# A change to a kernel

A Trainium2 kernel in Tile for eight cores. Each change is traced through the code before it is run; then its result is given, and at the end why.

## The inputs

From the reference program:

~~~python
D_MODEL = 1024
BATCH = 1
SEQ = 1024
DEPTH = 1
DEC_BATCH = 1
DEC_SEQ = 1024
PAST_LEN = 128
N_HEADS_A = 8
HEAD_DIM_A = 64
DILATED_CONFIGS = ((128, 1), (512, 4), (2048, 16))
N_HEADS_B = 8
Q_LORA_RANK = 256
KV_LORA_RANK = 128
QK_NOPE_DIM = 64
QK_ROPE_DIM = 32
V_HEAD_DIM = 64
WIDTH_A = N_HEADS_A * HEAD_DIM_A
WIDTH_B = N_HEADS_B * V_HEAD_DIM
MIX_WIDTH = WIDTH_A + WIDTH_B
IN_PROJ_WIDTH = 3 * WIDTH_A + Q_LORA_RANK + KV_LORA_RANK + QK_ROPE_DIM
D_FF = 2816
CONV_WIDTH = 3
ROPE_THETA = 10000.0
EPS = 1e-6
Q_BLOCK = 128
NEG = -1e30
kernel_name = "hymba_dilated_mla_convffn_encoder"
_drawn_inputs = setup_float32
def setup_float32(seed: int = 0) -> dict:
    key = jax.random.key(0)
    ks = jax.random.split(key, 20)
    f32 = jnp.float32
    def w(k, shape, fan_in):
        return jax.random.normal(k, shape, f32) * (fan_in ** -0.5)
    def gain(k, shape):
        return 1.0 + 0.1 * jax.random.normal(k, shape, f32)
    return {
        "x_prompt": jax.random.normal(ks[0], (BATCH, SEQ, D_MODEL), f32),
        "x_sample": jax.random.normal(ks[1], (DEC_BATCH, DEC_SEQ, D_MODEL), f32),
        "g_attn": gain(ks[2], (DEPTH, D_MODEL)),
        "w_in": w(ks[3], (DEPTH, D_MODEL, IN_PROJ_WIDTH), D_MODEL),
        "g_q_lora": gain(ks[4], (DEPTH, Q_LORA_RANK)),
        "w_uq": w(ks[5], (DEPTH, Q_LORA_RANK, N_HEADS_B * (QK_NOPE_DIM + QK_ROPE_DIM)), Q_LORA_RANK),
        "g_kv_lora": gain(ks[6], (DEPTH, KV_LORA_RANK)),
        "w_ukv": w(ks[7], (DEPTH, KV_LORA_RANK, N_HEADS_B * (QK_NOPE_DIM + V_HEAD_DIM)), KV_LORA_RANK),
        "g_out_a": gain(ks[8], (DEPTH, WIDTH_A)),
        "g_out_b": gain(ks[9], (DEPTH, WIDTH_B)),
        "w_o": w(ks[10], (DEPTH, MIX_WIDTH, D_MODEL), MIX_WIDTH),
        "g_ffn": gain(ks[11], (DEPTH, D_MODEL)),
        "w_up": w(ks[12], (DEPTH, D_MODEL, 2 * D_FF), D_MODEL),
        "w_conv": w(ks[13], (DEPTH, CONV_WIDTH, 2 * D_FF), CONV_WIDTH),
        "b_conv": 0.02 * jax.random.normal(ks[14], (DEPTH, 2 * D_FF), f32),
        "w_down": w(ks[15], (DEPTH, D_FF, D_MODEL), D_FF),
        "g_final": gain(ks[16], (D_MODEL,)),
    }
def setup_float32(seed=0):
    import zlib
    import numpy as np
    out = dict(_drawn_inputs(seed))
    spreads = {}
    factors = {'b_conv': 5.052}
    for name, (base, spread) in spreads.items():
        noise = np.random.default_rng([zlib.crc32(name.encode()), seed]).standard_normal(out[name].shape)
        drawn = base * np.exp(spread * noise) if base else spread * noise
        out[name] = __import__('jax').numpy.asarray(drawn.astype(out[name].dtype))
    for name, factor in factors.items():
        out[name] = (out[name] * factor).astype(out[name].dtype)
    return out
def setup_inputs():
    return {k: jnp.asarray(v).astype(jnp.bfloat16) for k, v in setup_float32(0).items()}
~~~

## The kernel

This version passes the check below. Parts that the changes do not touch are left out, as marked.

~~~python
# ... lines 1 to 3 stand in the diff
from concourse import bass, mybir
F32 = mybir.dt.float32
# ... lines 6 to 12 stand in the diff
NF = DFF // 128
def input_shard_spec():
    return {}
def _bf(a):
    return np.asarray(a, np.float32).astype(ml_dtypes.bfloat16)
def _ln2_pair():
    target = 8.0 * np.log(2.0)
    best = None
    for i in range(128):
        a = 1.0 + i / 128.0
        b = float(_bf(target / a))
# ... lines 24 to 27 left out
def _const_tables():
# ... lines 29 to 35 left out
    pos = [0]
    def put(name, arr):
        cols[name] = (pos[0], arr.shape[1])
        parts.append(np.asarray(arr, np.float32))
        pos[0] += arr.shape[1]
    eye = np.eye(128)
    put("I", eye)
# ... lines 43 to 68 left out
    for hh in range(2):
# ... lines 70 to 72 left out
        mult = (np.abs(d) <= 64).astype(int) + (d % 4 == 0).astype(int)
        put(f"m{hh}", np.where(mult == 2, cb, np.where(mult == 1, 0.0, neg)))
    sel = np.zeros((128, 2))
    sel[0, 0] = 1.0
    sel[32, 1] = 1.0
    put("sel", sel)
    return cols, _bf(np.concatenate(parts, axis=1))
def _core_tables():
# ... lines 81 to 83 left out
    for r in range(8):
        t = (128 * r + p).astype(np.float32)
        for n, dim in ((0, 64), (2, 32)):
            half = dim // 2
            inv = np.float32(10000.0) ** (-np.arange(half, dtype=np.float32) * np.float32(2.0 / dim))
            d = np.arange(128) % half
            ang = inv[d][:, None].astype(np.float32) * t[None, :]
            out[r, :, n * 128 : n * 128 + 128] = np.cos(ang)
            out[r, :, (n + 1) * 128 : (n + 1) * 128 + 128] = np.sin(ang)
        out[r, 0, 512] = 0.0 if r == 0 else 1.0
        out[r, 32, 512] = 0.0 if r == 7 else 1.0
    return out.reshape(1024, 513)
def kernel(tc: tile.TileContext, ins: dict, outs: list) -> None:
    nc = tc.nc
# ... lines 98 to 107 stand in the diff
        def __init__(self, start, end):
            self.pos, self.end = start, end
        def __call__(self, shape, dtype, name):
            size = (int(np.prod(shape[1:])) * mybir.dt.size(dtype) + 31) // 32 * 32
            o = self.pos
            self.pos += size
            assert self.pos <= self.end, (name, o, size, self.end)
            return sb.tile(shape, dtype, name=name, offset=o)
    at = Arena(0, 212800)
    X = [ins["x_prompt"], ins["x_sample"]]
    pid = nc.sync.partition_id()
    nct = sum(v[1] for v in cols.values())
    nc0 = cols["RA"][0]
    ct = at([128, nct], BF, "ct")
    def C(name):
        o, n = cols[name]
        return ct[:, o : o + n]
    rt = at([128, 513], F32, "rt")
    xn = at([128, 2, D], BF, "xn")
    xh = at([64, 2, D], BF, "xh")
    vr0 = at([16, 128], BF, "vr0")
    vrA = at([128, 128], BF, "vrA")
    vrB = at([64, 128], BF, "vrB")
    gfin = at([128, D], BF, "gfin")
    vec0 = at([128, 16], F32, "vec0")
    vec = at([128, 192], F32, "vec")
    gate = at([1, 16], BF, "gate")
    w_o = at([128, 8, D], BF, "w_o")
    p_upg = at.pos
    w_upg = at([128, 8, DFF], BF, "w_upg")
    p_upv = at.pos
    w_upv = at([128, 8, DFF], BF, "w_upv")
    p_wd = at.pos
    w_d0 = at([128, NF // 2, D], BF, "w_d0")
    p_wd1 = at.pos
    w_d1 = at([128, NF // 2, D], BF, "w_d1")
    p_r = at.pos
    w_up = (w_upg, w_upv)
    fr = Arena(p_wd, p_r)
    w_in = fr([128, 8, 1952], BF, "w_in")
    w_uq = fr([128, 2, 768], BF, "w_uq")
    w_ukv = fr([128, 8, 128], BF, "w_ukv")
    hnT = fr([128, 8, 2, 128], BF, "hnT")
    hn = fr([128, 2, D], BF, "hn")
    nc.vector.memset(vr0[:], 0.0)
    nc.scalar.dma_start(out=ct[:, 0:nc0], in_=cdram[:, 0:nc0])
    nc.scalar.dma_start(out=vr0[0:8, :], in_=ins["g_attn"][0].rearrange("(r c) -> r c", c=128))
    nc.scalar.dma_start(out=vr0[8:10, :], in_=ins["g_q_lora"][0].rearrange("(r c) -> r c", c=128))
# ... lines 156 to 162 stand in the diff
    nc.sync.dma_start(out=rt[:], in_=rdram[bass.ds(pid * 128, 128), :])
    nc.sync.dma_start(out=ct[:, nc0:], in_=cdram[:, nc0:])
    nc.sync.dma_start(out=w_in[:, :, 512:1024], in_=win[:, :, 512:1024])
    nc.sync.dma_start(out=w_in[:, :, 1024:1536], in_=win[:, :, 1024:1536])
    nc.sync.dma_start(out=w_uq[:], in_=ins["w_uq"][0].rearrange("(k p) c -> p k c", p=128))
    nc.sync.dma_start(out=w_ukv[:], in_=ins["w_ukv"][0].rearrange("p (h c) -> p h c", c=128))
    wc = ins["w_conv"][0].rearrange("t (r c) -> (t r) c", c=128)
    nc.sync.dma_start(out=vrA[:], in_=wc[0:128])
# ... lines 171 to 183 stand in the diff
    vA = at([128, 8, 2, 65], BF, "vA")
    qTB = at([128, 8, 2, 128], BF, "qTB")
    kTB = at([128, 8, 2, 128], BF, "kTB")
    vB = at([128, 8, 2, 65], BF, "vB")
    osA = at([128, 10, 2, 64], BF, "osA")
    osB = [at([128, 10, 64], BF, f"osB{s}") for s in range(2)]
    k23 = at([128, 2, 4, 8, 32], BF, "k23")
    p_or = at.pos
    orA = at([128, 8, 2, 64], BF, "orA")
    orB = [at([128, 8, 64], BF, f"orB{s}") for s in range(2)]
    ohA = at([64, 8, 2, 64], BF, "ohA")
    ohB = [at([64, 8, 64], BF, f"ohB{s}") for s in range(2)]
    p_end = at.pos
    at = Arena(p_upv, p_wd)
    q_s = at([64, 8, 2, 128], BF, "q_s")
    k_s = at([64, 8, 2, 128], BF, "k_s")
    vA_s = at([128, 8, 2, 65], BF, "vA_s")
    qB_s = at([128, 8, 2, 128], BF, "qB_s")
# ... lines 202 to 241 stand in the diff
                hal[0:1], src[127:128, 0:8], remote_sem=sem, rearrange="R p S f -> S p R f"
            )
            inc += cc.remote_dma_broadcast_einops(
                hal[32:33], src[0:1, 2:10], remote_sem=sem, rearrange="R p S f -> S p R f"
# ... lines 246 to 459 stand in the diff
    pnext = [at([128, 8, 128], BF, "pnext")] * 2
    p23 = [[at([128, 4, 256], BF, f"p23{h}") for h in range(2)]] * 2
    pb = [at([128, 1024], BF, f"pb{n}") for n in range(3)]
    vm4 = at([128, 4, 2, 2, 65], BF, "vm4")
    for s in range(2):
        nc.vector.tensor_copy(
            k23[0:65, s].rearrange("p c r i -> p r c i"), kTA[0:65, :, s].rearrange("p r (c i) -> p r c i", c=4)
# ... lines 467 to 471 left out
    vAv = vA.rearrange("p (h r) s d -> p h r (s d)", h=2)
# ... lines 473 to 475 left out
    with tc.psum_pool(name="ps2", bufs=2) as ps:
        def mm(out, lhsT, rhs, start):
            nc.tensor.matmul(out, lhsT=lhsT, rhs=rhs, start=start, stop=True, skip_group_check=True)
        def big():
            return ps.tile([128, 1024], F32, tag="S", name="S", bufs=2)
        def acc():
            return ps.tile([128, 4, 128], F32, tag="O", name="O", bufs=4)
        def s_own(s):
            S = big()
            for b in range(2):
                mm(S[:, b * 512 : b * 512 + 512], C("aI"), C("own").unsqueeze(1).to_broadcast([128, 4, 128]), True)
            for R in range(8):
                mm(S[:, R * 128 : R * 128 + 128], kTA[0:65, R, s], qTA[0:65, R, s], False)
            nc.scalar.activation(pown[s].rearrange("p r t -> p (r t)"), S[:], ACT.Exp, scale=0.125)
        def s_half(s):
            S = big()
# ... lines 492 to 504 left out
        def s_23(s, h):
            S = big()
# ... lines 507 to 514 left out
        def s_b(s, R, n):
            S = big()
# ... lines 517 to 519 left out
        O = {}
# ... lines 521 to 550 left out
        def norm(ty, s):
            for b in range(2):
                o = O[ty, s][b]
                r = rec[:, (ty * 2 + s) * 2 + b, :]
                nc.vector.reciprocal(r, o[:, :, 64])
                nc.vector.tensor_tensor(
                    out=(osB[s][:, 1 + 4 * b : 5 + 4 * b] if ty else osA[:, 1 + 4 * b : 5 + 4 * b, s]), in0=o[:, :, 0:64],
                    in1=r.unsqueeze(2).to_broadcast([128, 4, 64]), op=ALU.mult,
                )
            done(ty, s)
# ... lines 561 to 569 left out
                steps.append((lambda s=s, R=R, n=n: s_b(s, R, n), lambda s=s, R=R, n=n: pv_b(s, R, n)))
                n += 1
        prev = None
        for S_, PV_ in steps:
            S_()
            if prev:
# ... lines 576 to 582 stand in the diff
    diag = r1([128, 3, 128], F32, "diag")
    onef = r1([128, 128], F32, "onef")
# ... lines 585 to 659 stand in the diff
            nc.vector.tensor_copy(x2T[:, m], b[:, 0:260])
        ss_mm(6)
# ... lines 662 to 668 stand in the diff
            )
            mm(rsb[:, o : o + n], onef[0:n], diag[0:n, i], True)
        for m in range(8):
            nc.vector.scalar_tensor_tensor(
                out=hT[:, m], in0=x2T[:, m], scalar=vec[:, 176 + m : 177 + m], in1=rsb[:, 0:260], op0=ALU.mult,
                op1=ALU.mult,
            )
        for f in range(NF):
            i = f % NT
            for g in range(2):
                b = bank()
                for k in range(8):
                    mm(b[:, 0:260], w_up[g][:, k, f * 128 : f * 128 + 128], hT[:, k], k == 0)
                t = (tg, tv)[g][i]
                v = b[:, 0:260].rearrange("p (s t) -> p s t", s=2)
                ch = g * NF + f
                w0 = vec[:, ch : ch + 1]
                w1 = vec[:, 44 + ch : 45 + ch]
                w2 = vec[:, 88 + ch : 89 + ch]
                nc.scalar.activation(t[:], v[:, :, 1:129], ACT.Identity, scale=w1, bias=vec[:, 132 + ch : 133 + ch])
                nc.vector.scalar_tensor_tensor(out=t[:], in0=v[:, :, 0:128], scalar=w0, in1=t[:], op0=ALU.mult, op1=ALU.add)
                nc.vector.scalar_tensor_tensor(out=t[:], in0=v[:, :, 2:130], scalar=w2, in1=t[:], op0=ALU.mult, op1=ALU.add)
            nc.scalar.activation(sg[i][:], tg[i][:], ACT.Silu)
            nc.gpsimd.tensor_tensor(
                out=aT[:, f].rearrange("p (s t) -> p s t", s=2), in0=sg[i][:], in1=tv[i][:], op=ALU.mult
            )
        for s in range(2):
            b = [bank(), bank()]
# ... lines 697 to 714 left out
            with tc.collective(replica_groups=GROUPS, shared_outs=[yr[s][:]], sems=1) as cy:
                inc = cy.remote_dma_broadcast_einops(yr[s][:], y[s][:], remote_sem=cy.sems[0], repeat="R p f -> S p R f")
                cy.wait_inc(cy.sems[0], inc, acquire=[yr[s][:]])
            nc.sync.dma_start(out=outs[s][0].rearrange("(r p) f -> p r f", p=128), in_=yr[s][:])
~~~

## The check

Each version is built for the chip and then run in the instruction-level simulator with its race detector on. The run must end, and the outputs must be finite and agree with the reference within bounds. A version can fail by a data race, a semaphore race, a deadlock, NaN or inf, wrong values, a read of memory that it has not written, or a refusal by the build. The simulator fills memory that was never written with NaN and refuses most reads of bytes that still belong to an earlier tile. Tile gives a tile its slot at its first write; tiles of one tag take their slots in the order in which the code first writes them, while other ready work may be reordered; a deadlock over slots is found when the kernel is built.

## Change 1, to the kernel above

~~~diff
--- before.py
+++ after.py
@@ -1,3 +1,4 @@
+import contextlib
 import numpy as np
 import ml_dtypes
 import concourse.tile as tile
@@ -6,7 +7,7 @@
 BF = mybir.dt.bfloat16
 ACT = mybir.ActivationFunctionType
 ALU = mybir.AluOpType
-PE = mybir.EngineType.PE
+ET = mybir.EngineType
 EPS = 1e-6
 GROUPS = [list(range(8))]
 D, DFF = 1024, 2816
@@ -98,10 +99,7 @@
     cols, ctab = _const_tables()
     cdram = nc.inline_tensor(ctab, name="ctab")
     rdram = nc.inline_tensor(_core_tables(), name="rtab")
-    with (
-        tc.sbuf_pool(name="sb", bufs=1) as sb,
-        tc.manual_schedule(engines={PE, mybir.EngineType.SP}),
-    ):
+    with tc.sbuf_pool(name="sb", bufs=1) as sb:
         _body(tc, nc, ins, outs, sb, cols, cdram, rdram)
 def _body(tc, nc, ins, outs, sb, cols, cdram, rdram):
     class Arena:
@@ -156,7 +154,6 @@
     nc.scalar.dma_start(out=vr0[10:11, :], in_=ins["g_kv_lora"][0].rearrange("(r c) -> r c", c=128))
     for s in range(2):
         nc.sync.dma_start(out=xn[:, s, :], in_=X[s][0, bass.ds(pid * 128, 128), :])
-    nc.vector.memset(xh[:], 0.0)
     win = ins["w_in"][0].rearrange("(k p) c -> p k c", p=128)
     nc.sync.dma_start(out=w_in[:, :, 1536:1952], in_=win[:, :, 1536:1952])
     nc.sync.dma_start(out=w_in[:, :, 0:512], in_=win[:, :, 0:512])
@@ -171,13 +168,9 @@
     nc.sync.dma_start(out=vrB[0:4, :], in_=wc[128:132])
     nc.sync.dma_start(out=vrB[4:48, :], in_=ins["b_conv"][0].rearrange("(r c) -> r c", c=128))
     nc.sync.dma_start(out=vrB[48:56, :], in_=ins["g_ffn"][0].rearrange("(r c) -> r c", c=128))
-    nc.sync.dma_start(out=vrB[56:64, 0:64], in_=ins["g_out_a"][0].rearrange("(r c) -> r c", c=64))
-    nc.sync.dma_start(out=vrB[56:64, 64:128], in_=ins["g_out_b"][0].rearrange("(r c) -> r c", c=64))
-    for s in range(2):
-        nc.sync.dma_start(out=xh[0:1, s, :], in_=X[s][0, bass.ds((pid * 128 + 1023) % 1024, 1), :])
-        nc.sync.dma_start(out=xh[32:33, s, :], in_=X[s][0, bass.ds((pid * 128 + 128) % 1024, 1), :])
-    wo = ins["w_o"][0]
-    nc.sync.dma_start(out=w_o[0:64, :, :], in_=wo[0:512, :].rearrange("(r p) c -> p r c", p=64))
+    nc.sync.dma_start(out=vrB[56:60, :], in_=ins["g_out_a"][0].rearrange("(r c) -> r c", c=128))
+    nc.sync.dma_start(out=vrB[60:64, :], in_=ins["g_out_b"][0].rearrange("(r c) -> r c", c=128))
+    wo = ins["w_o"][0].rearrange("(r p) c -> p r c", p=128)
     wup = ins["w_up"][0].rearrange("(k p) c -> p k c", p=128)
     qTA = at([128, 8, 2, 128], BF, "qTA")
     kTA = at([128, 8, 2, 128], BF, "kTA")
@@ -202,40 +195,51 @@
     kB_s = at([64, 8, 2, 128], BF, "kB_s")
     kr_s = at([32, 2, 128], BF, "kr_s")
     vB_s = at([128, 8, 2, 65], BF, "vB_s")
-    nc.vector.memset(qTA[64:65], 0.0)
-    nc.vector.memset(kTA[64:65], 1.0)
-    nc.vector.memset(qTB[96:97], 0.0)
-    nc.vector.memset(kTB[96:97], 1.0)
-    for t in (ohA, *ohB):
-        nc.vector.memset(t[:], 0.0)
-    for t in (osA, *osB):
-        nc.vector.memset(t[:, 0:1], 0.0)
-        nc.vector.memset(t[:, 9:10], 0.0)
-    nc.vector.memset(vA_s[:, :, :, 64:65], 1.0)
-    nc.vector.memset(vB_s[:, :, :, 64:65], 1.0)
     def v4(t):
         return t.rearrange("p r s t -> p r (s t)")
-    with tc.collective(
-        replica_groups=GROUPS,
-        shared_outs=[t[:] for t in (qTA, kTA, vA, qTB, kTB, vB, orA, *orB, ohA, *ohB)],
-        sems=5,
-    ) as cc:
-        _front(
-            tc, nc, at, C, rt, xn, xh, vr0, vrA, vrB, vec0, vec, hn, hnT, w_in, w_uq, w_ukv,
-            qTA, kTA, vA, qTB, kTB, vB, q_s, k_s, vA_s, qB_s, kB_s, kr_s, vB_s, cc, v4,
-        )
+    wk = at
+    mid = Arena(p_wd, p_wd1)
+    front = [
+        nc, wk, C, rt, xn, xh, vr0, vrA, vrB, vec0, vec, hn, hnT, w_in, w_uq, w_ukv,
+        qTA, kTA, vA, qTB, kTB, vB, q_s, k_s, vA_s, qB_s, kB_s, kr_s, vB_s, v4,
+    ]
+    with contextlib.ExitStack() as es:
+        es.enter_context(tc.manual_schedule(engines={ET.PE, ET.SP, ET.DVE, ET.Activation, ET.Pool}))
+        ps1 = es.enter_context(contextlib.ExitStack())
+        pool = ps1.enter_context(tc.psum_pool(name="ps1", bufs=8))
+        env = _norm_x(pool, *front)
+        for s in range(2):
+            nc.sync.dma_start(out=xh[0:1, s, :], in_=X[s][0, bass.ds((pid * 128 + 1023) % 1024, 1), :])
+            nc.sync.dma_start(out=xh[32:33, s, :], in_=X[s][0, bass.ds((pid * 128 + 128) % 1024, 1), :])
+        nc.sync.dma_start(out=w_o[:, 0:4, :], in_=wo[:, 0:4])
+        nc.gpsimd.memset(qTA[64:65], 0.0)
+        nc.gpsimd.memset(kTA[64:65], 1.0)
+        nc.gpsimd.memset(qTB[96:97], 0.0)
+        nc.gpsimd.memset(kTB[96:97], 1.0)
+        for t in (ohA, *ohB):
+            nc.gpsimd.memset(t[:], 0.0)
+        for t in (osA, *osB):
+            nc.vector.memset(t[:, 0:1], 0.0)
+            nc.vector.memset(t[:, 9:10], 0.0)
+        nc.vector.memset(vA_s[:, :, :, 64:65], 1.0)
+        nc.vector.memset(vB_s[:, :, :, 64:65], 1.0)
+        cc = es.enter_context(tc.collective(
+            replica_groups=GROUPS,
+            shared_outs=[t[:] for t in (qTA, kTA, vA, qTB, kTB, vB, orA, *orB, ohA, *ohB)],
+            sems=5,
+        ))
+        _front(pool, env, cc, *front)
+        ps1.close()
         nc.sync.dma_start(out=gate[0:1, 0:8], in_=vB[0:1, 0, 0, 0:8])
-        nc.sync.dma_start(out=w_o[64:128, :, :], in_=wo[512:1024, :].rearrange("(r p) c -> p r c", p=64))
-        nc.sync.dma_start(out=gfin[:], in_=ins["g_final"][:].unsqueeze(0).to_broadcast([128, D]))
-        for f0 in range(0, DFF, 704):
-            nc.sync.dma_start(out=w_upg[:, :, f0 : f0 + 704], in_=wup[:, :, f0 : f0 + 704])
-            if f0 < 1408:
-                nc.sync.dma_start(out=w_upv[:, :, f0 : f0 + 704], in_=wup[:, :, DFF + f0 : DFF + f0 + 704])
+        nc.sync.dma_start(out=w_o[:, 4:8, :], in_=wo[:, 4:8])
+        def load_up(g, c):
+            nc.sync.dma_start(
+                out=w_up[g][:, :, c * 704 : c * 704 + 704],
+                in_=wup[:, :, g * DFF + c * 704 : g * DFF + c * 704 + 704],
+            )
+        load_up(0, 0)
+        load_up(1, 0)
         wdn = ins["w_down"][0].rearrange("(r p) c -> p r c", p=128)
-        for r in range(8):
-            nc.vector.tensor_scalar(
-                out=w_o[:, r, :], in0=w_o[:, r, :], scalar1=vec[:, 184 + r : 185 + r], scalar2=None, op0=ALU.mult
-            )
         def send_o(src, dst, hal, sem):
             inc = cc.remote_dma_broadcast_einops(dst, src[:, 1:9], remote_sem=sem, rearrange="R p S f -> S p R f")
             inc += cc.remote_dma_broadcast_einops(
@@ -246,214 +250,280 @@
             )
             return inc
         incs = {}
+        onorm = _ONorm(nc, mid, orA, orB, ohA, ohB)
         def done(ty, s):
             if ty == 0 and s == 1:
                 incs[2] = send_o(v4(osA), v4(orA), v4(ohA), cc.sems[2])
             if ty == 1:
                 incs[3 + s] = send_o(osB[s], orB[s], ohB[s], cc.sems[3 + s])
+            if ty == 1 and s == 0:
+                for r in range(8):
+                    nc.vector.tensor_scalar(
+                        out=w_o[:, r, :], in0=w_o[:, r, :], scalar1=vec[:, 184 + r : 185 + r], scalar2=None, op0=ALU.mult
+                    )
+                cc.wait_inc(cc.sems[2], incs[2], acquire=[orA[:], ohA[:]])
+                nc.sync.dma_start(out=gate[0:1, 8:16], in_=orA[0:1, 0, 0, 0:8])
+                load_up(0, 1)
+                load_up(1, 1)
+                nc.sync.dma_start(out=gfin[:], in_=ins["g_final"][:].unsqueeze(0).to_broadcast([128, D]))
+                onorm(0, (0, 1))
         at = Arena(p_wd1, p_r)
         _attention(tc, nc, sb, at, C, qTA, kTA, vA, qTB, kTB, vB, osA, osB, k23, done)
-        cc.wait_inc(cc.sems[2], incs[2], acquire=[orA[:], ohA[:]])
         for s in range(2):
             cc.wait_inc(cc.sems[3 + s], incs[3 + s], acquire=[orB[s][:], ohB[s][:]])
-        nc.sync.dma_start(out=gate[0:1, 8:16], in_=orB[1][0:1, 0, 0:8])
-        for f0 in range(1408, DFF, 704):
-            nc.sync.dma_start(out=w_upv[:, :, f0 : f0 + 704], in_=wup[:, :, DFF + f0 : DFF + f0 + 704])
+        nc.sync.dma_start(out=gate[0:1, 0:8], in_=orB[1][0:1, 0, 0:8])
+        for c in (2, 3):
+            load_up(0, c)
+            load_up(1, c)
+        nc.sync.dma_start(out=w_d1[:], in_=wdn[:, NF // 2 :])
         nc.sync.dma_start(out=w_d0[:], in_=wdn[:, 0 : NF // 2])
-        nc.sync.dma_start(out=w_d1[:], in_=wdn[:, NF // 2 :])
+        onorm(1, (0,))
+        onorm(1, (1,))
     r1 = Arena(p_r, p_or)
     r2 = Arena(p_or, p_end)
     ry = Arena(p_upv, p_wd)
     ryr = Arena(p_upg, p_upv)
-    _ffn(tc, nc, outs, r1, r2, ry, ryr, Arena, C, xn, xh, vec, gfin, w_o, w_up, (w_d0, w_d1), orA, orB, ohA, ohB)
-def _front(
-    tc, nc, at, C, rt, xn, xh, vr0, vrA, vrB, vec0, vec, hn, hnT, w_in, w_uq, w_ukv,
-    qTA, kTA, vA, qTB, kTB, vB, q_s, k_s, vA_s, qB_s, kB_s, kr_s, vB_s, cc, v4,
-):
+    with tc.manual_schedule(engines={ET.PE, ET.SP}):
+        _ffn(tc, nc, outs, r1, r2, ry, ryr, mid, onorm, C, xn, xh, vec, gfin, w_o, w_up, (w_d0, w_d1))
+class _ONorm:
+    def __init__(self, nc, at, orA, orB, ohA, ohB):
+        self.nc = nc
+        self.src = ((128, orA, orB), (64, ohA, ohB))
+        self.onm = at([128, 8, 2, 128], BF, "onm")
+        self.onh = at([64, 8, 2, 128], BF, "onh")
+        self.sq = [at([128, 512], BF, "osq"), at([64, 512], BF, "ohsq")]
+        self.st = [at([128, 4], F32, "s4"), at([64, 4], F32, "s4h")]
+        self.half = at([128, 2], F32, "mhalf")
+        self.first = True
+    def __call__(self, ty, ss):
+        nc = self.nc
+        if self.first:
+            nc.vector.memset(self.half[:], -0.5)
+            self.first = False
+        for i, (n, rA, rB) in enumerate(self.src):
+            d = self.st[i]
+            for s in ss:
+                src = rB[s][0:n] if ty else rA[0:n, :, s]
+                c = 2 * ty + s
+                q = self.sq[i].rearrange("p (r d) -> p r d", r=8)
+                if i == 0 or ty == 0:
+                    nc.vector.scalar_tensor_tensor(
+                        out=q, in0=src, scalar=1.0, in1=src, op0=ALU.mult, op1=ALU.mult, accum_out=d[:, c : c + 1]
+                    )
+                else:
+                    nc.scalar.activation(q, src, ACT.Square, accum_out=d[:, c : c + 1])
+            e = d[:, 2 * ty + ss[0] : 2 * ty + ss[-1] + 1]
+            nc.gpsimd.tensor_scalar(out=e, in0=e, scalar1=1.0 / 512, scalar2=EPS, op0=ALU.mult, op1=ALU.add)
+            nc.gpsimd.tensor_tensor(out=e, in0=e, in1=self.half[0:n, 0 : len(ss)], op=ALU.pow)
+        for i, (n, rA, rB) in enumerate(self.src):
+            for s in ss:
+                src = rB[s][0:n] if ty else rA[0:n, :, s]
+                c = 2 * ty + s
+                nc.vector.tensor_scalar(
+                    out=(self.onm, self.onh)[i][:, 4 * ty : 4 * ty + 4, s].rearrange("p h (e d) -> p h e d", e=2),
+                    in0=src.rearrange("p (h e) d -> p h e d", e=2), scalar1=self.st[i][:, c : c + 1], scalar2=None,
+                    op0=ALU.mult,
+                )
+def _helpers(nc, ps):
+    def bank():
+        return ps.tile([128, 512], F32, tag="b", name="bank")
+    def mm(out, lhsT, rhs, start, stop=True):
+        nc.tensor.matmul(out, lhsT=lhsT, rhs=rhs, start=start, stop=stop, skip_group_check=True)
+    return bank, mm
+def _norm_x(
+    ps,
+    nc, at, C, rt, xn, xh, vr0, vrA, vrB, vec0, vec, hn, hnT, w_in, w_uq, w_ukv,
+    qTA, kTA, vA, qTB, kTB, vB, q_s, k_s, vA_s, qB_s, kB_s, kr_s, vB_s, v4,
+) -> tuple:
     junk = at([128, D], BF, "junk")
     st = at([128, 16], F32, "st")
     mh = at([128, 4], F32, "mh")
+    nc.vector.memset(mh[:], -0.5)
+    bank, mm = _helpers(nc, ps)
+    pv = bank()
+    mm(pv[:, 0:16], vr0[:], C("I")[0:16, 0:16], True)
+    nc.vector.tensor_copy(vec0[:], pv[:, 0:16])
+    for s in range(2):
+        if s == 0:
+            nc.scalar.activation(junk[:], xn[:, 0, :], ACT.Square, accum_out=st[:, 0:1])
+        else:
+            nc.vector.scalar_tensor_tensor(
+                out=hn[:, 1, :], in0=xn[:, 1, :], scalar=1.0, in1=xn[:, 1, :], op0=ALU.mult, op1=ALU.mult,
+                accum_out=st[:, 1:2],
+            )
+        nc.gpsimd.tensor_scalar(
+            out=st[:, s : s + 1], in0=st[:, s : s + 1], scalar1=1.0 / D, scalar2=EPS, op0=ALU.mult, op1=ALU.add
+        )
+        nc.gpsimd.tensor_tensor(out=st[:, 4 + s : 5 + s], in0=st[:, s : s + 1], in1=mh[:, 0:1], op=ALU.pow)
+    for s in range(2):
+        nc.vector.tensor_scalar(
+            out=hn[:, s, :], in0=xn[:, s, :], scalar1=st[:, 4 + s : 5 + s], scalar2=None, op0=ALU.mult
+        )
+    for s in range(2):
+        for k4 in range(2):
+            b = bank()
+            for kk in range(4):
+                k = 4 * k4 + kk
+                mm(b[:, kk * 128 : kk * 128 + 128], hn[:, s, k * 128 : k * 128 + 128], C("Pm"), True)
+            for kk in range(4):
+                k = 4 * k4 + kk
+                src = b[:, kk * 128 : kk * 128 + 128]
+                if kk % 2 == 0:
+                    nc.scalar.activation(hnT[:, k, s], src, ACT.Copy, scale=vec0[:, k : k + 1])
+                else:
+                    nc.vector.tensor_scalar(
+                        out=hnT[:, k, s], in0=src, scalar1=vec0[:, k : k + 1], scalar2=None, op0=ALU.mult
+                    )
+    nc.gpsimd.memset(xh[:], 0.0)
+    return junk, st, mh
+def _front(
+    ps, env, cc,
+    nc, at, C, rt, xn, xh, vr0, vrA, vrB, vec0, vec, hn, hnT, w_in, w_uq, w_ukv,
+    qTA, kTA, vA, qTB, kTB, vB, q_s, k_s, vA_s, qB_s, kB_s, kr_s, vB_s, v4,
+):
+    junk, st, mh = env
+    bank, mm = _helpers(nc, ps)
     ropea = [at([128, 2, 2, 128], BF, f"ropea{i}") for i in range(2)]
     ropeb = [at([128, 2, 2, 128], BF, f"ropeb{i}") for i in range(2)]
     cn = at([128, 2, 416], BF, "cn")
     cT = at([128, 3, 2, 128], BF, "cT")
     kra = at([32, 2, 2, 128], BF, "kra")
     wqr = at([128, 2, 8, 32], BF, "wqr")
-    nc.vector.memset(mh[:], -0.5)
-    with tc.psum_pool(name="ps1", bufs=8) as ps:
-        def bank():
-            return ps.tile([128, 512], F32, tag="b", name="bank")
-        def mm(out, lhsT, rhs, start, stop=True):
-            nc.tensor.matmul(out, lhsT=lhsT, rhs=rhs, start=start, stop=stop, skip_group_check=True)
-        pv = bank()
-        mm(pv[:, 0:16], vr0[:], C("I")[0:16, 0:16], True)
-        nc.vector.tensor_copy(vec0[:], pv[:, 0:16])
-        nc.scalar.activation(junk[:], xn[:, 0, :], ACT.Square, accum_out=st[:, 0:1])
-        nc.vector.scalar_tensor_tensor(
-            out=hn[:, 1, :], in0=xn[:, 1, :], scalar=1.0, in1=xn[:, 1, :], op0=ALU.mult, op1=ALU.mult,
-            accum_out=st[:, 1:2],
+    def hrhs(k):
+        return hnT[:, k].rearrange("p s t -> p (s t)")
+    def fl(t):
+        return t.rearrange("p m s t -> p (m s t)")
+    def cosb(n, rows, reps):
+        t = rt[0:rows, n * 128 : n * 128 + 128]
+        return t.unsqueeze(1).to_broadcast([rows, reps, 128])
+    bl = [bank(), bank()]
+    for s in range(2):
+        for k in range(8):
+            mm(bl[s][:, 0:416], hnT[:, k, s, :], w_in[:, k, 1536:1952], k == 0, k == 7)
+        nc.scalar.activation(junk[:, 0:256], bl[s][:, 0:256], ACT.Square, accum_out=st[:, 8 + s : 9 + s], scale=1.0 / 16)
+        nc.scalar.activation(
+            junk[:, 256:384], bl[s][:, 256:384], ACT.Square, accum_out=st[:, 10 + s : 11 + s],
+            scale=float(128.0**-0.5),
         )
-        nc.vector.tensor_scalar(
-            out=st[:, 0:2], in0=st[:, 0:2], scalar1=1.0 / D, scalar2=EPS, op0=ALU.mult, op1=ALU.add
-        )
-        nc.gpsimd.tensor_tensor(out=st[:, 4:6], in0=st[:, 0:2], in1=mh[:, 0:2], op=ALU.pow)
+        nc.vector.tensor_copy(cn[:, s, 384:416], bl[s][:, 384:416])
+    nc.gpsimd.tensor_scalar(out=st[:, 8:12], in0=st[:, 8:12], scalar1=EPS, scalar2=None, op0=ALU.add)
+    nc.gpsimd.tensor_tensor(out=st[:, 12:16], in0=st[:, 8:12], in1=mh[:], op=ALU.pow)
+    for s in range(2):
+        for o, n, c in ((0, 256, 12), (256, 128, 14)):
+            nc.vector.tensor_scalar(
+                out=cn[:, s, o : o + n], in0=bl[s][:, o : o + n], scalar1=st[:, c + s : c + s + 1], scalar2=None,
+                op0=ALU.mult,
+            )
+    def proj(g, hp):
+        b = bank()
+        for m in range(2):
+            c0 = g * 512 + hp * 256 + m * 128
+            for k in range(8):
+                mm(b[:, m * 256 : m * 256 + 256], w_in[:, k, c0 : c0 + 128], hrhs(k), k == 0, k == 7)
+        return b
+    def rope_in(b, i, n):
+        src = b[:].rearrange("p (g t) -> p g t", g=4)
+        for t, m in ((ropea[i], n), (ropeb[i], n + 1)):
+            nc.vector.tensor_tensor(
+                out=t.rearrange("p m s t -> p (m s) t"), in0=src, in1=cosb(m, 128, 4), op=ALU.mult
+            )
+    def rope_out(dst, hp, i):
+        for e in range(2):
+            b = bank()
+            mm(b[0:64], C("I")[:, 64 * e : 64 * e + 64], fl(ropea[i]), True, False)
+            mm(b[0:64], C("RA")[:, 64 * e : 64 * e + 64], fl(ropeb[i]), False)
+            d = dst.rearrange("p (q m e) s t -> p q m e (s t)", q=2, e=2)[:, hp, :, e]
+            nc.scalar.activation(d, b[0:64].rearrange("p (m t) -> p m t", m=2), ACT.Copy)
+    def latent_T():
+        b0, b1 = bank(), bank()
         for s in range(2):
-            nc.vector.tensor_scalar(
-                out=hn[:, s, :], in0=xn[:, s, :], scalar1=st[:, 4 + s : 5 + s], scalar2=None, op0=ALU.mult
-            )
-        for k2 in range(4):
-            b = bank()
-            for kk in range(2):
-                for s in range(2):
-                    k = 2 * k2 + kk
-                    mm(
-                        b[:, kk * 256 + s * 128 : kk * 256 + s * 128 + 128],
-                        hn[:, s, k * 128 : k * 128 + 128], C("Pm"), True,
-                    )
-            for kk in range(2):
-                k = 2 * k2 + kk
-                src = b[:, kk * 256 : kk * 256 + 256].rearrange("p (s t) -> p s t", s=2)
-                if kk == 0:
-                    nc.scalar.activation(hnT[:, k], src, ACT.Copy, scale=vec0[:, k : k + 1])
-                else:
-                    nc.vector.tensor_scalar(
-                        out=hnT[:, k], in0=src, scalar1=vec0[:, k : k + 1], scalar2=None, op0=ALU.mult
-                    )
-        def hrhs(k):
-            return hnT[:, k].rearrange("p s t -> p (s t)")
-        def fl(t):
-            return t.rearrange("p m s t -> p (m s t)")
-        def cosb(n, rows, reps):
-            t = rt[0:rows, n * 128 : n * 128 + 128]
-            return t.unsqueeze(1).to_broadcast([rows, reps, 128])
-        bl = [bank(), bank()]
-        for s in range(2):
-            for k in range(8):
-                mm(bl[s][:, 0:416], hnT[:, k, s, :], w_in[:, k, 1536:1952], k == 0, k == 7)
-            nc.scalar.activation(junk[:, 0:256], bl[s][:, 0:256], ACT.Square, accum_out=st[:, 8 + s : 9 + s], scale=1.0 / 16)
-            nc.scalar.activation(
-                junk[:, 256:384], bl[s][:, 256:384], ACT.Square, accum_out=st[:, 10 + s : 11 + s],
-                scale=float(128.0**-0.5),
-            )
-            nc.vector.tensor_copy(cn[:, s, 384:416], bl[s][:, 384:416])
-        nc.vector.tensor_scalar(out=st[:, 8:12], in0=st[:, 8:12], scalar1=EPS, scalar2=None, op0=ALU.add)
-        nc.gpsimd.tensor_tensor(out=st[:, 12:16], in0=st[:, 8:12], in1=mh[:], op=ALU.pow)
-        for s in range(2):
-            for o, n, c in ((0, 256, 12), (256, 128, 14)):
-                nc.vector.tensor_scalar(
-                    out=cn[:, s, o : o + n], in0=bl[s][:, o : o + n], scalar1=st[:, c + s : c + s + 1], scalar2=None,
-                    op0=ALU.mult,
-                )
-        nc.gpsimd.tensor_copy(wqr[:], w_uq.rearrange("p k (h c) -> p k h c", c=96)[:, :, :, 64:96])
-        def proj(g, hp):
-            b = bank()
             for m in range(2):
-                c0 = g * 512 + hp * 256 + m * 128
-                for k in range(8):
-                    mm(b[:, m * 256 : m * 256 + 256], w_in[:, k, c0 : c0 + 128], hrhs(k), k == 0, k == 7)
-            return b
-        def rope_in(b, i, n):
-            src = b[:].rearrange("p (g t) -> p g t", g=4)
-            for t, m in ((ropea[i], n), (ropeb[i], n + 1)):
-                nc.vector.tensor_tensor(
-                    out=t.rearrange("p m s t -> p (m s) t"), in0=src, in1=cosb(m, 128, 4), op=ALU.mult
-                )
-        def rope_out(dst, hp, i):
-            for e in range(2):
-                b = bank()
-                mm(b[0:64], C("I")[:, 64 * e : 64 * e + 64], fl(ropea[i]), True, False)
-                mm(b[0:64], C("RA")[:, 64 * e : 64 * e + 64], fl(ropeb[i]), False)
-                d = dst.rearrange("p (q m e) s t -> p q m e (s t)", q=2, e=2)[:, hp, :, e]
-                nc.scalar.activation(d, b[0:64].rearrange("p (m t) -> p m t", m=2), ACT.Copy)
-        def latent_T():
-            b0, b1 = bank(), bank()
-            for s in range(2):
-                for m in range(2):
-                    mm(b0[:, m * 256 + s * 128 : m * 256 + s * 128 + 128], cn[:, s, m * 128 : m * 128 + 128], C("I"), True)
-                mm(b1[:, s * 128 : s * 128 + 128], cn[:, s, 256:384], C("I"), True)
-                mm(b1[0:32, 256 + s * 128 : 384 + s * 128], cn[:, s, 384:416], C("I"), True)
-            for m in range(3):
-                src = (b0, b0, b1)[m][:, (m % 2) * 256 : (m % 2) * 256 + 256].rearrange("p (s t) -> p s t", s=2)
-                nc.scalar.activation(cT[:, m], src, ACT.Copy, scale=vec0[:, 8 + m : 9 + m])
-            krsrc = b1[0:32, 256:512].rearrange("p (s t) -> p s t", s=2)
-            for i in range(2):
-                nc.vector.tensor_tensor(out=kra[:, i], in0=krsrc, in1=cosb(2 + i, 32, 2), op=ALU.mult)
-        order = [(0, 0), (0, 1), (1, 0), (1, 1)]
-        for n, (g, hp) in enumerate(order):
-            b = proj(g, hp)
-            if n:
-                pg, php = order[n - 1]
-                rope_out((q_s, k_s)[pg], php, (n - 1) % 2)
-            rope_in(b, n % 2, 0)
-            if n == 1:
-                latent_T()
-        sA = cc.sems[0]
-        inc = cc.remote_dma_broadcast_einops(v4(qTA)[0:64], v4(q_s), remote_sem=sA, rearrange="R p S f -> S p R f")
-        for s in range(2):
-            b = bank()
-            for k in range(8):
-                mm(b[:], hnT[:, k, s, :], w_in[:, k, 1024:1536], k == 0, k == 7)
-            if s == 0:
-                rope_out(k_s, 1, 1)
-            nc.vector.tensor_copy(vA_s[:, :, s, 0:64], b[:].rearrange("p (h d) -> p h d", h=8))
-        inc += cc.remote_dma_broadcast_einops(v4(kTA)[0:64], v4(k_s), remote_sem=sA, rearrange="R p S f -> S p R f")
-        inc += cc.remote_dma_broadcast_einops(v4(vA), v4(vA_s), remote_sem=sA, rearrange="R p S f -> S p R f")
-        cc.wait_inc(sA, inc, acquire=[qTA[:], kTA[:], vA[:]])
-        wq = w_uq.rearrange("p k (h c) -> p k h c", c=96)
-        cqf = [cT[:, m].rearrange("p s t -> p (s t)") for m in range(2)]
-        ckf = cT[:, 2].rearrange("p s t -> p (s t)")
-        br = bank()
-        for j in range(2):
+                mm(b0[:, m * 256 + s * 128 : m * 256 + s * 128 + 128], cn[:, s, m * 128 : m * 128 + 128], C("I"), True)
+            mm(b1[:, s * 128 : s * 128 + 128], cn[:, s, 256:384], C("I"), True)
+            mm(b1[0:32, 256 + s * 128 : 384 + s * 128], cn[:, s, 384:416], C("I"), True)
+        for m in range(3):
+            src = (b0, b0, b1)[m][:, (m % 2) * 256 : (m % 2) * 256 + 256].rearrange("p (s t) -> p s t", s=2)
+            nc.scalar.activation(cT[:, m], src, ACT.Copy, scale=vec0[:, 8 + m : 9 + m])
+        krsrc = b1[0:32, 256:512].rearrange("p (s t) -> p s t", s=2)
+        for i in range(2):
+            nc.vector.tensor_tensor(out=kra[:, i], in0=krsrc, in1=cosb(2 + i, 32, 2), op=ALU.mult)
+    order = [(0, 0), (0, 1), (1, 0), (1, 1)]
+    for n, (g, hp) in enumerate(order):
+        b = proj(g, hp)
+        if n:
+            pg, php = order[n - 1]
+            rope_out((q_s, k_s)[pg], php, (n - 1) % 2)
+        rope_in(b, n % 2, 0)
+        if n == 1:
+            latent_T()
+    sA = cc.sems[0]
+    inc = cc.remote_dma_broadcast_einops(v4(qTA)[0:64], v4(q_s), remote_sem=sA, rearrange="R p S f -> S p R f")
+    for s in range(2):
+        b = bank()
+        for k in range(8):
+            mm(b[:], hnT[:, k, s, :], w_in[:, k, 1024:1536], k == 0, k == 7)
+        if s == 0:
+            rope_out(k_s, 1, 1)
+        nc.vector.tensor_copy(vA_s[:, :, s, 0:64], b[:].rearrange("p (h d) -> p h d", h=8))
+    inc += cc.remote_dma_broadcast_einops(v4(kTA)[0:64], v4(k_s), remote_sem=sA, rearrange="R p S f -> S p R f")
+    inc += cc.remote_dma_broadcast_einops(v4(vA), v4(vA_s), remote_sem=sA, rearrange="R p S f -> S p R f")
+    cc.wait_inc(sA, inc, acquire=[qTA[:], kTA[:], vA[:]])
+    wq = w_uq.rearrange("p k (h c) -> p k h c", c=96)
+    cqf = [cT[:, m].rearrange("p s t -> p (s t)") for m in range(2)]
+    ckf = cT[:, 2].rearrange("p s t -> p (s t)")
+    nc.vector.tensor_copy(wqr[:], w_uq.rearrange("p k (h c) -> p k h c", c=96)[:, :, :, 64:96])
+    br = bank()
+    for j in range(2):
+        for k in range(2):
+            mm(
+                br[:, j * 256 : j * 256 + 256], wqr[:, k, 4 * j : 4 * j + 4].rearrange("p h c -> p (h c)"), cqf[k],
+                k == 0, k == 1,
+            )
+    rope_in(br, 0, 2)
+    bkr = bank()
+    mm(bkr[0:32, 0:256], C("I")[0:32, 0:32], kra[:, 0].rearrange("p s t -> p (s t)"), True, False)
+    mm(bkr[0:32, 0:256], C("RB")[0:32, 0:32], kra[:, 1].rearrange("p s t -> p (s t)"), False)
+    nc.vector.tensor_copy(kr_s.rearrange("p s t -> p (s t)"), bkr[0:32, 0:256])
+    for hp in range(4):
+        b = bank()
+        for e in range(2):
+            mm(b[0:64, e * 256 : e * 256 + 256], w_ukv[:, 2 * hp + e, 0:64], ckf, True)
+        if hp % 2:
+            nc.scalar.activation(fl(kB_s[:, 2 * hp : 2 * hp + 2]), b[0:64, :], ACT.Copy)
+        else:
+            nc.vector.tensor_copy(fl(kB_s[:, 2 * hp : 2 * hp + 2]), b[0:64, :])
+    sB = cc.sems[1]
+    inc = cc.remote_dma_broadcast_einops(v4(kTB)[0:64], v4(kB_s), remote_sem=sB, rearrange="R p S f -> S p R f")
+    inc += cc.remote_dma_broadcast_einops(v4(kTB)[64:96], kr_s.rearrange("p s t -> p (s t)"), remote_sem=sB, repeat="R p f -> S p R f")
+    for s in range(2):
+        b = bank()
+        mm(b[:], cT[:, 2, s, :], w_ukv[:, :, 64:128], True)
+        nc.vector.tensor_copy(vB_s[:, :, s, 0:64], b[:].rearrange("p (h d) -> p h d", h=8))
+    inc += cc.remote_dma_broadcast_einops(v4(vB), v4(vB_s), remote_sem=sB, rearrange="R p S f -> S p R f")
+    for hp in range(4):
+        b = bank()
+        for e in range(2):
+            h = 2 * hp + e
             for k in range(2):
-                mm(
-                    br[:, j * 256 : j * 256 + 256], wqr[:, k, 4 * j : 4 * j + 4].rearrange("p h c -> p (h c)"), cqf[k],
-                    k == 0, k == 1,
-                )
-        rope_in(br, 0, 2)
-        bkr = bank()
-        mm(bkr[0:32, 0:256], C("I")[0:32, 0:32], kra[:, 0].rearrange("p s t -> p (s t)"), True, False)
-        mm(bkr[0:32, 0:256], C("RB")[0:32, 0:32], kra[:, 1].rearrange("p s t -> p (s t)"), False)
-        nc.vector.tensor_copy(kr_s.rearrange("p s t -> p (s t)"), bkr[0:32, 0:256])
-        for hp in range(4):
-            b = bank()
-            for e in range(2):
-                mm(b[0:64, e * 256 : e * 256 + 256], w_ukv[:, 2 * hp + e, 0:64], ckf, True)
-            if hp % 2:
-                nc.scalar.activation(fl(kB_s[:, 2 * hp : 2 * hp + 2]), b[0:64, :], ACT.Copy)
-            else:
-                nc.vector.tensor_copy(fl(kB_s[:, 2 * hp : 2 * hp + 2]), b[0:64, :])
-        sB = cc.sems[1]
-        inc = cc.remote_dma_broadcast_einops(v4(kTB)[0:64], v4(kB_s), remote_sem=sB, rearrange="R p S f -> S p R f")
-        inc += cc.remote_dma_broadcast_einops(v4(kTB)[64:96], kr_s.rearrange("p s t -> p (s t)"), remote_sem=sB, repeat="R p f -> S p R f")
-        for s in range(2):
-            b = bank()
-            mm(b[:], cT[:, 2, s, :], w_ukv[:, :, 64:128], True)
-            nc.vector.tensor_copy(vB_s[:, :, s, 0:64], b[:].rearrange("p (h d) -> p h d", h=8))
-        inc += cc.remote_dma_broadcast_einops(v4(vB), v4(vB_s), remote_sem=sB, rearrange="R p S f -> S p R f")
-        for hp in range(4):
-            b = bank()
-            for e in range(2):
-                h = 2 * hp + e
-                for k in range(2):
-                    mm(b[0:64, e * 256 : e * 256 + 256], wq[:, k, h, 0:64], cqf[k], k == 0, k == 1)
-            for e in range(2):
-                h = 2 * hp + e
-                j, o = h // 4, 32 * (h % 4)
-                mm(b[64:96, e * 256 : e * 256 + 256], C("I")[:, o : o + 32], ropea[0][:, j].rearrange("p s t -> p (s t)"), True, False)
-                mm(b[64:96, e * 256 : e * 256 + 256], C("RB")[:, o : o + 32], ropeb[0][:, j].rearrange("p s t -> p (s t)"), False)
-            if hp % 2:
-                nc.scalar.activation(fl(qB_s[0:96, 2 * hp : 2 * hp + 2]), b[0:96, :], ACT.Copy)
-            else:
-                nc.vector.tensor_copy(fl(qB_s[0:96, 2 * hp : 2 * hp + 2]), b[0:96, :])
-        inc += cc.remote_dma_broadcast_einops(v4(qTB)[0:96], v4(qB_s)[0:96], remote_sem=sB, rearrange="R p S f -> S p R f")
-        cc.wait_inc(sB, inc, acquire=[qTB[:], kTB[:], vB[:]])
-        pv = bank()
-        mm(pv[:, 0:128], vrA[:], C("I"), True)
-        pv2 = bank()
-        mm(pv2[:, 0:64], vrB[:], C("I")[0:64, 0:64], True)
-        nc.vector.tensor_copy(vec[:, 0:128], pv[:, 0:128])
-        nc.vector.tensor_copy(vec[:, 128:192], pv2[:, 0:64])
-        nc.vector.tensor_scalar(out=xh[:], in0=xh[:], scalar1=rt[0:64, 512:513], scalar2=None, op0=ALU.mult)
+                mm(b[0:64, e * 256 : e * 256 + 256], wq[:, k, h, 0:64], cqf[k], k == 0, k == 1)
+        for e in range(2):
+            h = 2 * hp + e
+            j, o = h // 4, 32 * (h % 4)
+            mm(b[64:96, e * 256 : e * 256 + 256], C("I")[:, o : o + 32], ropea[0][:, j].rearrange("p s t -> p (s t)"), True, False)
+            mm(b[64:96, e * 256 : e * 256 + 256], C("RB")[:, o : o + 32], ropeb[0][:, j].rearrange("p s t -> p (s t)"), False)
+        if hp % 2:
+            nc.scalar.activation(fl(qB_s[0:96, 2 * hp : 2 * hp + 2]), b[0:96, :], ACT.Copy)
+        else:
+            nc.vector.tensor_copy(fl(qB_s[0:96, 2 * hp : 2 * hp + 2]), b[0:96, :])
+    inc += cc.remote_dma_broadcast_einops(v4(qTB)[0:96], v4(qB_s)[0:96], remote_sem=sB, rearrange="R p S f -> S p R f")
+    cc.wait_inc(sB, inc, acquire=[qTB[:], kTB[:], vB[:]])
+    pv = bank()
+    mm(pv[:, 0:128], vrA[:], C("I"), True)
+    pv2 = bank()
+    mm(pv2[:, 0:64], vrB[:], C("I")[0:64, 0:64], True)
+    nc.vector.tensor_copy(vec[:, 0:128], pv[:, 0:128])
+    nc.vector.tensor_copy(vec[:, 128:192], pv2[:, 0:64])
+    nc.vector.tensor_scalar(out=xh[:], in0=xh[:], scalar1=rt[0:64, 512:513], scalar2=None, op0=ALU.mult)
 def _attention(tc, nc, sb, at, C, qTA, kTA, vA, qTB, kTB, vB, osA, osB, k23, done):
     pown = [at([128, 8, 128], BF, f"pown{s}") for s in range(2)]
     pprev = [at([128, 8, 128], BF, "pprev")] * 2
@@ -576,7 +646,7 @@
                 prev()
             prev = PV_
         prev()
-def _ffn(tc, nc, outs, r1, r2, ry, ryr, Arena, C, xn, xh, vec, gfin, w_o, w_up, w_d, orA, orB, ohA, ohB):
+def _ffn(tc, nc, outs, r1, r2, ry, ryr, mid, onorm, C, xn, xh, vec, gfin, w_o, w_up, w_d):
     NT = 3
     x2T = r1([128, 8, 260], BF, "x2T")
     hT = r1([128, 8, 260], BF, "hT")
@@ -585,75 +655,65 @@
     rsc = r1([128, 3], F32, "rsc")
     chunks = ((0, 128), (128, 128), (132, 128))
     nc.vector.memset(onef[:], 1.0)
-    s4 = r1([128, 4], F32, "s4")
-    s4h = r1([64, 4], F32, "s4h")
     fs = r1([128, 8], F32, "fs")
     fe = r1([128, 4], F32, "fe")
-    p = r1.pos
     aT = r1([128, NF, 256], BF, "aT")
-    ov = Arena(p, r1.pos)
-    onm = ov([128, 8, 2, 128], BF, "onm")
-    onh = ov([64, 8, 2, 128], BF, "onh")
     sg = [r1([128, 2, 128], BF, f"sg{i}") for i in range(NT)]
     tv = [r1([128, 2, 128], F32, f"tv{i}") for i in range(2)]
-    p = r2.pos
-    oT = r2([128, 8, 260], BF, "oT")
+    oT = mid([128, 8, 260], BF, "oT")
     tv.append(r2([128, 2, 128], F32, "tv2"))
-    ov = Arena(p, r2.pos)
-    tg = [ov([128, 2, 128], F32, f"tg{i}") for i in range(NT)]
+    tg = [r1([128, 2, 128], F32, f"tg{i}") for i in range(NT)]
     sqf = [r2([128, 260], BF, f"sqf{i}") for i in range(4)]
     y = [ry([128, D], BF, f"y{s}") for s in range(2)]
     junk = ry([128, D], BF, "junk2")
     yr = [ryr([128, 8, D], BF, f"yr{s}") for s in range(2)]
     nc.vector.memset(fe[:], -0.5)
-    for ty in range(2):
-        for n, dst, out, rA, rB in ((128, s4, onm, orA, orB), (64, s4h, onh, ohA, ohB)):
-            for s in range(2):
-                src = rB[s][0:n] if ty else rA[0:n, :, s]
-                acc = dst[:, 2 * ty + s : 2 * ty + s + 1]
-                j = out[:, :, s, ty * 64 : ty * 64 + 64]
-                if n == 128:
-                    nc.vector.scalar_tensor_tensor(
-                        out=j, in0=src, scalar=1.0, in1=src, op0=ALU.mult, op1=ALU.mult, accum_out=acc
-                    )
-                else:
-                    nc.scalar.activation(j, src, ACT.Square, accum_out=acc)
-            for s in ((0, 1),) if not ty else ((0,), (1,)):
-                d = dst[:, 2 * ty + s[0] : 2 * ty + s[-1] + 1]
-                nc.vector.tensor_scalar(out=d, in0=d, scalar1=1.0 / 512, scalar2=EPS, op0=ALU.mult, op1=ALU.add)
-                nc.gpsimd.tensor_tensor(out=d, in0=d, in1=fe[0:n, 0 : len(s)], op=ALU.pow)
-            for s in range(2):
-                nc.vector.tensor_scalar(
-                    out=out[:, :, s, ty * 64 : ty * 64 + 64], in0=rB[s][0:n] if ty else rA[0:n, :, s],
-                    scalar1=dst[:, 2 * ty + s : 2 * ty + s + 1], scalar2=None, op0=ALU.mult,
-                )
-    with tc.psum_pool(name="ps3", bufs=8) as ps:
+    onm, onh = onorm.onm, onorm.onh
+    with tc.psum_pool(name="ps3", bufs=6) as ps:
         def bank():
             return ps.tile([128, 512], F32, tag="pr", name="pr")
+        def tbank():
+            return ps.tile([128, 512], F32, tag="tb", name="tb", bufs=2)
         def mm(out, lhsT, rhs, start):
             nc.tensor.matmul(out, lhsT=lhsT, rhs=rhs, start=start, stop=True, skip_group_check=True)
         def halo_cols(b, s):
             return b[:, s * 130 : s * 130 + 130 : 129]
-        for R in range(8):
+        def o_transpose(ty):
+            for R in range(4 * ty, 4 * ty + 4):
+                b = tbank()
+                for s in range(2):
+                    mm(b[:, s * 130 + 1 : s * 130 + 129], onm[:, R, s], C("PmT"), True)
+                    mm(halo_cols(b, s), onh[:, R, s], C("sel")[0:64], True)
+                if R % 2:
+                    nc.scalar.activation(oT[:, R], b[:, 0:260], ACT.Copy)
+                else:
+                    nc.vector.tensor_copy(oT[:, R], b[:, 0:260])
+        def mix_begin(m):
             b = bank()
             for s in range(2):
-                mm(b[:, s * 130 + 1 : s * 130 + 129], onm[:, R, s], C("PmT"), True)
-                mm(halo_cols(b, s), onh[:, R, s], C("sel")[0:64], True)
-            if R % 2:
-                nc.scalar.activation(oT[:, R], b[:, 0:260], ACT.Copy)
-            else:
-                nc.vector.tensor_copy(oT[:, R], b[:, 0:260])
-        ssb = bank()
+                mm(b[:, s * 130 + 1 : s * 130 + 129], xn[:, s, m * 128 : m * 128 + 128], C("I"), s == 0)
+                mm(halo_cols(b, s), xh[:, s, m * 128 : m * 128 + 128], C("sel")[0:64], False)
+            return b
+        def mix(m, b, ty):
+            for R in range(4 * ty, 4 * ty + 4):
+                mm(b[:, 0:260], w_o[:, R, m * 128 : m * 128 + 128], oT[:, R], False)
+        o_transpose(0)
+        mb = {}
+        for m in range(6):
+            mb[m] = mix_begin(m)
+        for m in range(6):
+            mix(m, mb[m], 0)
+        o_transpose(1)
+        ssb = tbank()
         def ss_mm(m):
             for i, (o, n) in enumerate(chunks):
                 mm(ssb[0:n, i : i + 1], sqf[m % 4][:, o : o + n], C("o1024")[:, 0:1], m == 0 and i == 0)
         for m in range(8):
-            b = bank()
-            for s in range(2):
-                mm(b[:, s * 130 + 1 : s * 130 + 129], xn[:, s, m * 128 : m * 128 + 128], C("I"), s == 0)
-                mm(halo_cols(b, s), xh[:, s, m * 128 : m * 128 + 128], C("sel")[0:64], False)
-            for R in range(8):
-                mm(b[:, 0:260], w_o[:, R, m * 128 : m * 128 + 128], oT[:, R], False)
+            if m > 5:
+                mb[m] = mix_begin(m)
+                mix(m, mb[m], 0)
+            b = mb[m]
+            mix(m, b, 1)
             if m > 1:
                 ss_mm(m - 2)
             nc.scalar.activation(sqf[m % 4][:], b[:, 0:260], ACT.Square)
@@ -662,7 +722,7 @@
         ss_mm(7)
         nc.vector.tensor_scalar(out=rsc[:], in0=ssb[:, 0:3], scalar1=EPS, scalar2=None, op0=ALU.add)
         nc.gpsimd.tensor_tensor(out=rsc[:], in0=rsc[:], in1=fe[:, 0:3], op=ALU.pow)
-        rsb = bank()
+        rsb = tbank()
         for i, (o, n) in enumerate(chunks):
             nc.vector.tensor_scalar(
                 out=diag[0:n, i], in0=C("I")[0:n, 0:n], scalar1=rsc[0:n, i : i + 1], scalar2=None, op0=ALU.mult
~~~

### Trace

1. Hunks in order.
   - The imports gain `contextlib`. `PE` becomes `ET`, and the outer manual schedule is dropped.
   - The `xh` memset moves to Pool. The `g_out` rows in `vrB` become 56:60 and 60:64, with width 128.
   - `w_o` is loaded in 128-row blocks.
   - A manual schedule over five engines now covers the front, the attention and the output norms. `ps1` opens before the collective and closes inside it.
   - `mid = Arena(p_wd, p_wd1)` holds `onm`, `onh`, scratch and later `oT`.
   - Weight loads are split through `load_up`, and `w_d1` now precedes `w_d0`.
   - `done(1, 0)` gains the `w_o` scaling, the wait on `sems[2]`, loads and `onorm(0, ...)`.
   - `_front` is split into `_norm_x` and `_front`.
   - `_ffn` gets tag `tb` with 2 bufs, tag `pr` with 6, and a mix split by `ty`.

2. Names and arguments. `front` lists `nc, wk, C, ... v4`, in the order of both signatures after `ps` and `ps, env, cc`. `_norm_x` returns `junk, st, mh`, which `_front` unpacks. The `_ffn` call and signature both carry 17 items. The printed use of `PE` is gone with the removed `with`. These names resolve.

3. Does the `g_out` layout still match `w_o`? `vec[:, 128:192]` is the transpose of `vrB`, so `vec[p, 184+r]` is `vrB[56+r, p]`. For r=0 this is g_out_a[p], for r=3 g_out_a[384+p], and for r=4 g_out_b[p]. `w_o[p, r]` is row 128r+p of the 1024. In `onm` block `4*ty + h`, position e*64+d is head 2h+e, giving column 128h+64e+d of its half. All three agree. Rows 0:4, 4:48, 48:56, 56:60 and 60:64 cover all 64 rows of `vrB` before its transpose reads it.

4. Front values. For each stream, `hnT[:, k, s]` takes bank columns kk*128, with kk=0..3 and k=4*k4+kk, so k runs 0..7. Each matmul there has start=True on disjoint columns. The Trainium skill's PSUM page says this clears bits and not data, and nothing accumulates, so the four results stand. ACT and DVE both read that bank; Tile serializes same-bank pairs of engines.
   The in-place Pool ops on `st` keep the same partitions, so no Q7 core reads another's output. Their operands are fp32 in SBUF, so Pool touches no PSUM.

5. Can `ps1`'s eight slots cycle with five engines in code order? `pv` takes slot 1, `hnT` 2 to 5, `bl` 6 and 7, and the first `proj` 8. The second `proj` reuses `pv`'s slot, read long before by the `vec0` copy. `rope_out` then reuses two `hnT` banks, whose evacuations stand earlier in the code. `latent_T` takes the other two. At each later claim, the bank eight back has had its last reader earlier in the code. With code order on every engine, such claims form no cycle.
   PSUM totals: `ps1` 8 banks; `ps2` 2 x 2 + 4 = 8, after `ps1.close()`; `ps3` 6 + 2 = 8.

6. Is `xh` written in order? The Pool memset at the end of `_norm_x` precedes the row DMAs for partitions 0 and 32, and the scaling by `rt` closes `_front`. Tile orders these overlapping writes. The `ohA` and `ohB` memsets, and the ones and zeros in `qTA`, `kTA`, `qTB`, `kTB`, all precede `tc.collective`, so peers cannot write first.

7. `done(1, 0)` reads `incs[2]`, set by `done(0, 1)`. Part of the step list that orders them is left out, so this order is not shown by the printed lines. Across cores, each core has sent `osA` and `osB[0]` before it waits on `sems[2]`, so if `incs[2]` exists there is no cross-core ring. The scaling of `w_o` needs `vec`, finished at the end of `_front`, and both `w_o` loads, queued on SP before attention.

8. `onorm` shapes. `q` is [n, 8, 64], as are `rA[0:n, :, s]` and `rB[s][0:n]`. The output view is [n, 4, 2, 64], as is the input view. For ty=0 `e` is columns 0:2 with `half[0:n, 0:2]`; for ty=1 one column at a time, 2 then 3. Accumulators are fp32. `half` is set to -0.5 on the first call. Halo rows other than 0 and 32 are zero, so they give zero times a finite EPS**-0.5.

9. Space. The r1 region holds five tensors of 4096 (20480), `vA` and `vB` (4160), `osA` and `osB` (5120): 29760 bytes. The new use is `x2T` 4160, `hT` 4160, `diag` 1536, `onef` 512, `rsc`, `fs`, `fe` 96, `aT` 11264, `sg` 1536, two `tv` 2048, three `tg` 3072: 28384. It fits by 1376. r2 holds 1024 + 4 x 544 = 3200 of 8192. `mid` holds 4096 + 4096 + 1024 + 1024 + 96 + 4160 = 14496 of 22528.

10. `mid` shares bytes with `w_in` and `w_d0`. `w_in`'s last readers are the projections in `_front`, ahead of `onorm(0)`. `w_d0` is the sharper case: its DMA is coded before `onorm(1, ...)` writes `onm` and before `_ffn` reads it. Could it overwrite `onm`? `onm` is released only after all its accessors, the last being the matmuls of `o_transpose(1)`. `w_d0` takes its bytes at first write, so its DMA holds on SP until then. `w_d1` stands ahead of it and needs only the attention tiles.

11. Does that held DMA make a ring? Nothing PE needs before the down projection is queued on SP behind `w_d0`. But `oT`, at mid offset 10336, also lies inside `w_d0`, and its first write is coded after `w_d0`'s. If code order bound those two tiles, `oT` would wait for `w_d0`, `w_d0` for `onm`, `onm` for `o_transpose(1)`, and that for tb slots freed by `oT` writes. They are different tags, and the stated rule orders first writes only within a tag. `onm` still holds its bytes, so `w_d0` cannot take its slot, while the `oT` evacuations are ready. With two tb slots, `o_transpose(1)` cannot finish before the first `oT` writes. Hence `oT` is placed first, and `w_d0` follows the last mix.

12. The mix. `mix_begin` for s=0 clears the bank. Halo columns 0 and 129, and all of s=1, meet clear bits and overwrite. The `ty` 0 and 1 passes then add over 0:260. Banks m=0..5 fill six slots; m=6 claims after m=0's Square and `x2T` copy, and m=7 after m=1's. `ssb` and `rsb` fit the two tb slots after the eight transposes. `sqf[m % 4]` is reused at m=4, after `ss_mm(0)` at m=2.

13. Weighing. Values, space and PSUM order close. What remains is possible rather than certain: a slot deadlock around `w_d0`, a builder objection to `ps1` closing inside a later-opened collective, and the unseen step order. The riskiest new access is `oT` and `onm` inside `w_d0`'s bytes, closed by `onm`'s late release and by slots being given at first write. The forecast is a pass, with deadlock as the main alternative.

Verdict before the run: it passes the check (chance of passing: 69 in 100).

### Result

The version deadlocked.

~~~text
concourse.bass_interp.DeadlockException: Deadlock detected!
Tile tb_1151 (needed by I-1152, InstMatmult from kernel.py::678) is waiting for a slot of tag 'tb' (without tag= or offset=, a tile's tag is its name) of pool 'ps3' (bufs=2); all of that tag's slots are held by tb_1139, tb_1145.
Tile yr0_1133 (needed by I-1982, InstRemoteDMABroadcastHostgenTriggerAnt from kernel.py::775) is waiting for a slot of tag 'offset=34208 bytes=16384 bufs=1 align_bytes=32' of pool 'sb' (bufs=1); live tiles on the bytes of that tag's free slots: w_upg_111.
Tile w_d0_113 (needed by I-1087, InstDMACopy from kernel.py::279) is waiting for a slot of tag 'offset=124320 bytes=22528 bufs=1 align_bytes=32' of pool 'sb' (bufs=1); live tiles on the bytes of that tag's free slots: onh_521, onm_520.
If the tiles on a line above must be live at the same time, raise bufs= for their tag or give some of them another tag.
If tiles on the same bytes must be live at the same time, give one of them other bytes, for example with offset= or a larger ring window.
Core 0, ins I-1144, InstTensorCopy from kernel.py::690 deadlocked waiting for instruction I-1087, InstDMACopy from kernel.py::279 to start in instruction I-1144
Core 0, ins I-1150, InstActivation from kernel.py::688 deadlocked waiting for instruction I-1087, InstDMACopy from kernel.py::279 to start in instruction I-1150
Core 0, ins I-1153, InstMatmult from kernel.py::678 deadlocked waiting for instruction I-1152, InstMatmult from kernel.py::678 to start in instruction I-1153
Core 0, ins I-1154, InstMatmult from kernel.py::678 deadlocked waiting for instruction I-1153, InstMatmult from kernel.py::678 to start in instruction I-1154
Core 0, ins I-1156, InstTensorCopy from kernel.py::690 deadlocked waiting for instruction I-1153, InstMatmult from kernel.py::678 to complete in instruction I-1156
Core 0, ins I-1156, InstTensorCopy from kernel.py::690 deadlocked waiting for instruction I-1155, InstMatmult from /
~~~

## Why change 1 failed

Another version passed the same check. Against the failing version (the hunks that bear on the fault; 2 others are left out):

~~~diff
--- before.py
+++ after.py
@@ -276,7 +276,6 @@
             load_up(0, c)
             load_up(1, c)
         nc.sync.dma_start(out=w_d1[:], in_=wdn[:, NF // 2 :])
-        nc.sync.dma_start(out=w_d0[:], in_=wdn[:, 0 : NF // 2])
         onorm(1, (0,))
         onorm(1, (1,))
     r1 = Arena(p_r, p_or)
@@ -720,6 +719,7 @@
             nc.vector.tensor_copy(x2T[:, m], b[:, 0:260])
         ss_mm(6)
         ss_mm(7)
+        nc.sync.dma_start(out=w_d[0][:], in_=wdn[:, 0 : NF // 2])
         nc.vector.tensor_scalar(out=rsc[:], in0=ssb[:, 0:3], scalar1=EPS, scalar2=None, op0=ALU.add)
         nc.gpsimd.tensor_tensor(out=rsc[:], in0=rsc[:], in1=fe[:, 0:3], op=ALU.pow)
         rsb = tbank()
~~~

The change places `nc.sync.dma_start(out=w_d0[:], in_=wdn[:, 0 : NF // 2])` before `onorm(1, (0,))`, `onorm(1, (1,))` and the whole of `_ffn`, while `mid = Arena(p_wd, p_wd1)` puts `onm`, `onh` and later `oT` inside `w_d0`'s 22528 bytes.

The message gives the ring. `w_d0_113` waits for its slot because `onh_521` and `onm_520` are live there. They stay live until the matmuls of `o_transpose(1)` have read them. A matmul needs `tb_1151`, but both slots of `tb` are held by `tb_1139` and `tb_1145`. Those are freed by the copies into `oT`, and I-1144 and I-1150 wait for I-1087, the `w_d0` DMA, to start. So `oT`, coded after `w_d0` on overlapping bytes, is ordered behind it. The rule comes from the message: tiles at fixed offsets on shared bytes take them in code order of first write. The `yr0` line is downstream of this stop.

The repair, in the two hunks shown, issues the load after `ss_mm(7)`, when every access to `onm`, `onh` and `oT` already stands earlier in the code. The hunks left out must bring `wdn` into `_ffn`, whose signature in the failing version lacks it. This cures the cycle.

On a chip. The build stops while the instructions are being ordered, so no program exists and nothing reaches a chip.

The trace in hindsight. Step 11 failed. It wrote out the exact ring, then dismissed it: "They are different tags, and the stated rule orders first writes only within a tag", and "Hence `oT` is placed first". It read a rule about one tag as freedom between fixed-offset tiles on the same bytes. The code showed the overlap: `oT` starts at 10336 in `mid` and ends at 14496, below 22528, and its first write follows the `w_d0` DMA. In the kernel before the change, `oT` came from `r2`, outside `w_d0`, and `onm` and `onh` from `r1`'s `aT` bytes, so the early load met none of them.

Step 10 was right that `w_d0` waits for `onm`. Step 13 named the slot deadlock only as possible, and its claim that the access of `oT` and `onm` inside `w_d0`'s bytes was "closed by `onm`'s late release and by slots being given at first write" is false: that late release is one link of the ring. Step 9's totals recount correctly: 28384 of 29760, 3200 of 8192, 14496 of 22528. Step 7's doubt about `incs[2]` is not a fault the message shows; the message names instructions of `_ffn`, which is coded after `done`, so `incs[2]` was set when it was read.

To carry over. When scratch moves into bytes that a prefetched weight will fill, list every tile on those bytes in code order of first write. A load coded between two of them closes a ring if the earlier tile's last reader needs, through a small slot ring, the later tile's writes.
